# A change to a kernel

A Trainium2 kernel in Tile for eight cores. Each change is traced through the code before it is run; then its result is given, and at the end why.

## The inputs

From the reference program:

~~~python
D_MODEL = 1024
BATCH = 1
SEQ = 256
DEPTH = 2
HEAD_DIM = 64
D_MIX = D_MODEL
RET_HEADS = D_MIX // 4 // HEAD_DIM
RET_W = RET_HEADS * HEAD_DIM
SWA_HEADS = D_MIX // 2 // HEAD_DIM
SWA_KV_HEADS = 2
SWA_GROUP = SWA_HEADS // SWA_KV_HEADS
SWA_W = SWA_HEADS * HEAD_DIM
SWA_KV_W = SWA_KV_HEADS * HEAD_DIM
CONV_CH = D_MIX - RET_W - SWA_W
CONV_GROUPS = 4
CONV_GROUP_DIM = CONV_CH // CONV_GROUPS
CONV_WIDTH = 31
WINDOW = 128
BLOCK = 128
RET_CHUNK = 128
ROPE_THETA = 500000.0
ROPE_DIM = HEAD_DIM // 4
RET_ROPE_THETA = 10000.0
D_FF = 256 * ((8 * D_MODEL // 3 + 255) // 256)
N_EXPERTS = 8
TOP_K = 2
D_FF_EXPERT = 7 * D_MODEL // 2
EPS = 1e-6
NEG_INF = -1e30
N_DENSE = (DEPTH + 1) // 2
N_MOE = DEPTH // 2
D_IN = 4 * RET_W + SWA_W + 2 * SWA_KV_W + 2 * CONV_CH
SPLITS = [RET_W, 2 * RET_W, 3 * RET_W, 4 * RET_W, 4 * RET_W + SWA_W,
          4 * RET_W + SWA_W + SWA_KV_W, 4 * RET_W + SWA_W + 2 * SWA_KV_W]
_drawn_inputs = setup_float32
def setup_float32(seed: int = 0) -> dict:
    key = jax.random.key(0)
    ks = jax.random.split(key, 24)
    f32 = jnp.float32
    def nrm(k, shape, scale):
        return jax.random.normal(k, shape, f32) * scale
    return {
        "x": nrm(ks[0], (BATCH, SEQ, D_MODEL), 1.0),
        "norm_mix_g": 1.0 + nrm(ks[1], (DEPTH, D_MODEL), 0.02),
        "w_in": nrm(ks[2], (DEPTH, D_MODEL, D_IN), D_MODEL ** -0.5),
        "ret_gn_g": 1.0 + nrm(ks[3], (DEPTH, RET_W), 0.02),
        "attn_sinks": nrm(ks[4], (DEPTH, SWA_HEADS), 0.5),
        "conv_dw_w": nrm(ks[5], (DEPTH, CONV_WIDTH, CONV_CH), CONV_WIDTH ** -0.5),
        "conv_dw_b": nrm(ks[6], (DEPTH, CONV_CH), 0.02),
        "conv_ln_g": 1.0 + nrm(ks[7], (DEPTH, CONV_CH), 0.02),
        "conv_ln_b": nrm(ks[8], (DEPTH, CONV_CH), 0.02),
        "conv_pw_w": nrm(ks[9], (DEPTH, CONV_GROUPS, CONV_GROUP_DIM, CONV_GROUP_DIM), CONV_GROUP_DIM ** -0.5),
        "w_out": nrm(ks[10], (DEPTH, D_MIX, D_MODEL), D_MIX ** -0.5),
        "norm_ffn_g": 1.0 + nrm(ks[11], (DEPTH, D_MODEL), 0.02),
        "ffn_w_gate": nrm(ks[12], (N_DENSE, D_MODEL, D_FF), D_MODEL ** -0.5),
        "ffn_w_up": nrm(ks[13], (N_DENSE, D_MODEL, D_FF), D_MODEL ** -0.5),
        "ffn_w_down": nrm(ks[14], (N_DENSE, D_FF, D_MODEL), D_FF ** -0.5),
        "moe_router": nrm(ks[15], (N_MOE, D_MODEL, N_EXPERTS), D_MODEL ** -0.5),
        "moe_w_gate": nrm(ks[16], (N_MOE, N_EXPERTS, D_MODEL, D_FF_EXPERT), D_MODEL ** -0.5),
        "moe_w_up": nrm(ks[17], (N_MOE, N_EXPERTS, D_MODEL, D_FF_EXPERT), D_MODEL ** -0.5),
        "moe_w_down": nrm(ks[18], (N_MOE, N_EXPERTS, D_FF_EXPERT, D_MODEL), D_FF_EXPERT ** -0.5),
        "final_norm_g": 1.0 + nrm(ks[19], (D_MODEL,), 0.02),
    }
def setup_float32(seed=0):
    import zlib
    import numpy as np
    out = dict(_drawn_inputs(seed))
    spreads = {}
    factors = {'ret_gn_g': 13.156,
     'attn_sinks': 8.801,
     'conv_ln_b': 3.444,
     'final_norm_g': 22.808,
     'conv_dw_b': 2.795,
     'conv_ln_g': 4.72,
     'norm_ffn_g': 3.585}
    for name, (base, spread) in spreads.items():
        noise = np.random.default_rng([zlib.crc32(name.encode()), seed]).standard_normal(out[name].shape)
        drawn = base * np.exp(spread * noise) if base else spread * noise
        out[name] = __import__('jax').numpy.asarray(drawn.astype(out[name].dtype))
    for name, factor in factors.items():
        out[name] = (out[name] * factor).astype(out[name].dtype)
    return out
def setup_inputs():
    return {k: jnp.asarray(v).astype(jnp.bfloat16) for k, v in setup_float32(0).items()}
~~~

## The kernel

This version passes the check below.

~~~python
import numpy as np
import concourse.bass as bass
from concourse import mybir
BF = mybir.dt.bfloat16
F32 = mybir.dt.float32
F16 = mybir.dt.float16
ALU = mybir.AluOpType
ACT = mybir.ActivationFunctionType
AX = mybir.AxisListType
CORES = ("core_a", "core_b", "hbm")
GROUPS = [list(range(8))]
WARM = 7
EPS = 1e-6
DH = 64
FFL = 352
FE = 3584
def input_shard_spec():
    return {
        "moe_w_gate": (None, CORES, None, None),
        "moe_w_up": (None, CORES, None, None),
        "moe_w_down": (None, CORES, None, None),
        "ffn_w_gate": (None, None, CORES),
        "ffn_w_up": (None, None, CORES),
        "ffn_w_down": (None, CORES, None),
    }
def _rope(theta, rot, half):
    inv = 1.0 / (theta ** (np.arange(half, dtype=np.float64) / half))
    ang = np.arange(256, dtype=np.float64)[None, :] * inv[:, None]
    c = np.ones((DH, 256))
    s = np.zeros((DH, 256))
    c[:half], c[half:rot] = np.cos(ang), np.cos(ang)
    s[:half], s[half:rot] = -np.sin(ang), np.sin(ang)
    return c, s
def _constants():
    cr, sr = _rope(10000.0, 64, 32)
    cs, ss = _rope(500000.0, 16, 8)
    cos = np.concatenate([cr, cs], 0)
    sin = np.concatenate([sr, ss], 0)
    perm = np.zeros((128, 128))
    for d in range(64):
        perm[(d + 32) % 64, d] = 1.0
        perm[64 + ((d + 8) % 16 if d < 16 else d), 64 + d] = 1.0
    p = np.arange(128)
    decay = np.zeros((4, 128, 256))
    for h in range(4):
        lg = np.log(1.0 - 2.0 ** (-5.0 - h))
        rel = np.arange(256)[None, :] - p[:, None]
        decay[h] = np.where(rel >= 0, np.exp(np.maximum(rel, 0) * lg) / 8, 0.0)
    mask = np.zeros((128, 256))
    mask[:, :128] = np.where(p[None, :] > p[:, None], 0.0, -8e30)
    mask[:, 128:] = np.where(p[None, :] <= p[:, None], 0.0, -8e30)
    upper = (p[:, None] < p[None, :]).astype(np.float64)
    rev = np.zeros((128, 32))
    for s in range(31):
        rev[30 - s, s] = 1.0
    jmask = np.zeros((128, 32))
    seli = np.zeros((128, 32))
    for j in range(4):
        jmask[32 * j:32 * j + 32, j::4] = 0.5
        seli[32 * j:32 * j + 32] = np.eye(32)
    iota = np.broadcast_to(np.arange(128)[None, :], (128, 128))
    bfc = np.concatenate([np.eye(128), perm, mask[:, 128:], mask, upper, rev, jmask, seli, iota, np.ones((128, 128))], 1)
    rot = np.concatenate([cos, perm @ sin], 1)
    decay = np.concatenate([decay, decay[:, :, :128]], 2)
    return bfc.astype(mybir.dt.np(BF)), rot.astype(np.float32), decay.astype(np.float32)
def kernel(tc, ins, outs):
    nc = tc.nc
    out = outs[0]
    bfc_np, rot_np, decay_np = _constants()
    bfc_d = nc.inline_tensor(bfc_np, name="c_bf")
    rot_d = nc.inline_tensor(rot_np, name="c_rot")
    decay_d = nc.inline_tensor(decay_np, name="c_decay")
    eid_d = nc.inline_tensor(np.arange(8, dtype=np.float32).reshape(8, 1), name="c_eid")
    pid = nc.sync.partition_id()
    gid = nc.gpsimd.partition_id()
    par = pid % 2
    head = pid // 2
    kvh = pid // 4
    from contextlib import ExitStack
    es = ExitStack()
    with es:
        const = es.enter_context(tc.sbuf_pool(name="const", bufs=1))
        big = es.enter_context(tc.sbuf_pool(name="big", bufs=1))
        keep = es.enter_context(tc.sbuf_pool(name="keep", bufs=1))
        psum = es.enter_context(tc.psum_pool(name="psum", bufs=8))
        early = ExitStack()
        work = two = early.enter_context(tc.sbuf_pool(name="early", bufs=1))
        def bank(shape, dt=F32, name="bank"):
            return psum.tile(shape, dt, tag="bank", name=name)
        def after(dma, gate):
            tc.add_manual_dep(dma.ins, gate.ins.name, mybir.DependencyInfo(mybir.DependencyClass.Sync, mybir.DependencyReason.DATA), reason="load pacing")
        def order(later, first):
            tc.add_manual_dep(later.ins, first.ins.name, mybir.DependencyInfo(mybir.DependencyClass.NoSync, mybir.DependencyReason.DATA), reason="issue order")
        def chain(*ins_):
            for a, b in zip(ins_, ins_[1:]):
                order(b, a)
        NB = bfc_np.shape[1]
        permf = const.tile([128, 128], F32, name="permf")
        cb = const.tile([128, NB], BF, name="cb")
        rot = const.tile([128, 512], F32, name="rot")
        decay = const.tile([128, 384], F32, name="decay")
        xin = work.tile([128, 2, 1024], BF, name="xin")
        xv = ins["x"][0].rearrange("(n p) d -> p n d", p=128)
        nc.sync.dma_start(out=xin[:, 0, :], in_=xv[:, 0, :])
        nc.scalar.dma_start(out=cb[:, 0:128], in_=bfc_d[:, 0:128])
        nc.sync.dma_start(out=xin[:, 1, :], in_=xv[:, 1, :])
        g8 = const.tile([8, 128], BF, name="g8")
        nc.scalar.dma_start(out=g8[:], in_=ins["norm_mix_g"][0].rearrange("(k p) -> k p", p=128))
        def load_win(l, gate=None):
            w = two.tile([128, 8, 480], BF, name="win", bufs=2)
            src = ins["w_in"][l].rearrange("(k p) c -> p k c", p=128)
            with nc.allow_non_contiguous_dma(reason="column shards"):
                def put(o, n, off):
                    d = nc.sync.dma_start(out=w[:, :, o:o + n], in_=src[:, :, bass.ds(off, n)])
                    if gate is not None:
                        after(d, gate)
                put(416, 32, pid * 32 + 1792)
                put(448, 32, pid * 32 + 2048)
                put(0, 64, head * 64)
                put(64, 64, pid * 64 + 1024)
                put(128, 64, head * 64 + 256)
                put(192, 64, kvh * 64 + 1536)
                put(320, 64, kvh * 64 + 1664)
                put(256, 32, pid * 32 + 512)
                put(288, 32, (pid + 1 - par * 2) * 32 + 512)
                put(384, 32, pid * 32 + 768)
            return w
        win = [load_win(0), None]
        nc.sync.dma_start(out=rot[:], in_=rot_d[:, :])
        nc.sync.dma_start(out=cb[:, 128:NB], in_=bfc_d[:, 128:NB])
        nc.sync.dma_start(out=decay[:], in_=decay_d[bass.ds(head, 1), :, :].rearrange("h p c -> (h p) c"))
        xsh = work.tile([128, 2, 128], BF, name="xsh")
        ident = cb[:, 0:128]
        perm = cb[:, 128:256]
        mask = cb[:, 256:640]
        upper = cb[:, 640:768]
        rev = cb[:, 768:800]
        jmask = cb[:, 800:832]
        seli = cb[:, 832:864]
        iota = cb[:, 864:992]
        ones = cb[:, 992:1120]
        cos, sin = rot[:, 0:256], rot[:, 256:512]
        onesf = const.tile([128, 128], F32, name="onesf")
        nc.vector.memset(onesf[:], 1.0)
        wz = const.tile([128, 256], BF, name="wz")
        nc.vector.memset(wz[:], 0.0)
        wps = bank([128, 256], name="warm")
        for _ in range(16):
            nc.tensor.matmul(wps[:], lhsT=wz[:, 0:128], rhs=wz[:], start=True, stop=True)
        identf = const.tile([128, 128], F32, name="identf")
        nc.vector.tensor_copy(identf[:], ident)
        id16 = const.tile([128, 128], F16, name="id16")
        nc.vector.tensor_copy(id16[:], ident)
        perm16 = const.tile([128, 128], F16, name="perm16")
        perm_i = [nc.vector.tensor_copy(permf[:], perm), nc.vector.tensor_copy(perm16[:], perm)]
        mhalf = const.tile([128, 8], F32, name="mhalf")
        nc.vector.memset(mhalf[:], -0.5)
        def load_small(l, gate=None, pgate=None):
            p = {}
            def ld(eng, **kw):
                d = eng.dma_start(**kw)
                t = gate if eng is nc.sync else pgate
                if t is not None:
                    after(d, t)
            p["wcat"] = two.tile([128, 1024], F16, name="wcat", bufs=2)
            p["wst"] = two.tile([96, 1024], BF, name="wst")
            p["wo_cv"] = two.tile([64, 1024], BF, name="wo_cv", bufs=1)
            p["pw"] = two.tile([32, 64], BF, name="pw", bufs=2)
            p["dww"] = two.tile([31, 32], BF, name="dww", bufs=2)
            p["dwb"] = two.tile([1, 32], BF, name="dwb", bufs=2)
            p["par1"] = two.tile([128, 4], BF, name="par1", bufs=2)
            p["sk"] = two.tile([128, 1], BF, name="sk", bufs=2)
            nc.vector.memset(p["par1"][:], 0.0)
            with nc.allow_non_contiguous_dma(reason="small parameters"):
                g = nc.gpsimd
                ld(g, out=p["dww"][:], in_=ins["conv_dw_w"][l, :, bass.ds(gid * 32, 32)])
                ld(g, out=p["dwb"][:], in_=ins["conv_dw_b"][l:l + 1, bass.ds(gid * 32, 32)])
                ld(g, out=p["sk"][:], in_=ins["attn_sinks"][l:l + 1, bass.ds(gid, 1)].to_broadcast([128, 1]))
                ld(g, out=p["pw"][:], in_=ins["conv_pw_w"][l].rearrange("g c d -> (g c) d")[bass.ds(gid * 32, 32), :])
                ld(g, out=p["par1"][64:96, 0:1], in_=ins["ret_gn_g"][l, bass.ds(gid * 32, 32)].unsqueeze(1))
                ld(g, out=p["par1"][96:128, 1:2], in_=ins["conv_ln_g"][l, bass.ds(gid * 32, 32)].unsqueeze(1))
                ld(g, out=p["par1"][96:128, 2:3], in_=ins["conv_ln_b"][l, bass.ds(gid * 32, 32)].unsqueeze(1))
                ld(nc.sync, out=p["wst"][0:64, :], in_=ins["w_out"][l, bass.ds(pid * 64 + 256, 64), :])
                ld(nc.sync, out=p["wst"][64:96, :], in_=ins["w_out"][l, bass.ds(pid * 32, 32), :])
                ld(nc.sync, out=p["wo_cv"][:], in_=ins["w_out"][l, bass.ds(head * 64 + 768, 64), :])
            return p
        def prep_small(p, gate):
            order_ = []
            dw4 = two.tile([31, 4, 32], BF, name="dw4", bufs=2)
            order_.append(nc.vector.tensor_copy(dw4[:], p["dww"][:].unsqueeze(1).to_broadcast([31, 4, 32])))
            p["par"] = two.tile([128, 4], F32, name="par", bufs=2)
            p["parh"] = two.tile([128, 4], F32, name="parh", bufs=2)
            p["sink"] = two.tile([128, 1], F32, name="sink", bufs=2)
            p["nsink"] = two.tile([128, 1], F32, name="nsink", bufs=2)
            ps = bank([128, 32], name="dwp")
            p["dwp"] = nc.tensor.matmul(ps[:], lhsT=dw4[:].rearrange("p j c -> p (j c)"), rhs=rev[0:31, :], start=True, stop=True)
            w3 = two.tile([128, 32], F32, name="w3", bufs=2)
            nc.vector.tensor_tensor(w3[:], ps[:], jmask, op=ALU.mult)
            wv = two.tile([128, 8], F32, name="wv", bufs=2)
            nc.vector.tensor_reduce(wv[:], w3[:].rearrange("p (q j) -> p q j", j=4), axis=AX.X, op=ALU.add)
            p["dg"] = two.tile([128, 8, 32], F16, name="dg", bufs=2)
            nc.vector.tensor_tensor(p["dg"][:], wv[:].unsqueeze(2).to_broadcast([128, 8, 32]), seli.unsqueeze(1).to_broadcast([128, 8, 32]), op=ALU.mult)
            order_.append(nc.vector.tensor_copy(p["par"][:], p["par1"][:]))
            order_.append(nc.vector.tensor_scalar(p["parh"][:], p["par1"][:], 0.5, None, op0=ALU.mult))
            order_.append(nc.vector.tensor_copy(p["sink"][:], p["sk"][:]))
            order_.append(nc.vector.tensor_scalar(p["nsink"][:], p["sk"][:], -1.0, None, op0=ALU.mult))
            for o in order_:
                order(o, gate)
        def prep_wcat(p):
            nc.gpsimd.tensor_copy(p["wcat"][0:96, :], p["wst"][:])
            pt = bank([64, 32], BF, name="pwt")
            p["pwt"] = nc.tensor.transpose(pt[:], p["pw"][:], ident[0:32, 0:32])
            pwT = two.tile([64, 32], BF, name="pwT", bufs=2)
            nc.vector.tensor_copy(pwT[:], pt[:])
            for hh in range(2):
                pf = bank([128, 512], name="pwf")
                p["pf"] = nc.tensor.matmul(pf[96:128, :], lhsT=pwT[:], rhs=p["wo_cv"][:, hh * 512:(hh + 1) * 512], start=True, stop=True)
                nc.scalar.activation(p["wcat"][96:128, hh * 512:(hh + 1) * 512], pf[96:128, :], ACT.Copy, scale=0.5)
        def gcol(src):
            t = const.tile([128, 1], BF, name="gc%d" % len(gcols))
            tf = const.tile([128, 1], F32, name="gf%d" % len(gcols))
            with nc.allow_non_contiguous_dma(reason="gain column"):
                nc.sync.dma_start(out=t[:], in_=src.unsqueeze(1))
            gcol_i.append(nc.vector.tensor_copy(tf[:], t[:]))
            gcols.append(tf)
            return tf
        gcols = []
        gcol_i = []
        def rstd_chain(ssq):
            ms = keep.tile([128, 2], F32, name="ms")
            nc.vector.tensor_scalar(ms[:], ssq, 1.0 / 1024, EPS, op0=ALU.mult, op1=ALU.add)
            r = keep.tile([128, 2], F32, name="rstd")
            i = nc.gpsimd.tensor_tensor(r[:], ms[:], mhalf[:, 0:2], op=ALU.pow)
            return r, i
        def rstd_bcast(r):
            dg = two.tile([128, 2, 128], F32, name="rdiag")
            for n in range(2):
                i = nc.vector.tensor_scalar(dg[:, n, :], identf[:], r[:, n:n + 1], None, op0=ALU.mult)
            while perm_i:
                order(perm_i.pop(), i)
            ps = bank([128, 256], name="rb")
            nc.tensor.matmul(ps[:], lhsT=onesf[:], rhs=dg[:].rearrange("p n t -> p (n t)"), start=True, stop=True)
            rb = two.tile([128, 256], F32, name="rbs")
            nc.scalar.copy(rb[:], ps[:])
            return ps, rb
        def mixer(l, hT, r, p, lo=None):
            w = win[l]
            parts = [hT] if lo is None else [hT, lo]
            HP = F16 if lo is None else F32
            zc = bank([64, 256], name="zc")
            for k in range(8):
                nc.tensor.matmul(zc[:], lhsT=w[:, k, 416:480], rhs=hT[:, k, :], start=(k == 0), stop=(k == 7))
            zq = [bank([128, 256], name="zq%d" % a) for a in range(2)]
            for a in range(2):
                for k in range(8):
                    nc.tensor.matmul(zq[a][:], lhsT=w[:, k, a * 128:(a + 1) * 128], rhs=hT[:, k, :], start=(k == 0), stop=(lo is None and k == 7))
                if a == 0 and lo is None:
                    rbp, rb = rstd_bcast(r)
            if lo is not None:
                prep_small(p, last)
                for a in range(2):
                    for k in range(8):
                        i = nc.tensor.matmul(zq[a][:], lhsT=w[:, k, a * 128:(a + 1) * 128], rhs=lo[:, k, :], start=False, stop=(k == 7))
                    if a == 0:
                        rbp, rb = rstd_bcast(r)
            zv = [bank([128, 160], name="zv%d" % n) for n in range(2)]
            for n in range(2):
                for i, h in enumerate(parts):
                    for k in range(8):
                        vend = nc.tensor.matmul(zv[n][:], lhsT=h[:, k, n * 128:(n + 1) * 128], rhs=w[:, k, 256:416], start=(i + k == 0), stop=(h is parts[-1] and k == 7))
                        if l == 0 and n + i + k == 0:
                            order(vend, p["dwp"])
                if n == 0:
                    vend0 = vend
                    if l == 0:
                        prep_wcat(p)
            cosr = two.tile([128, 256], F32, name="cosr", tag="cosr")
            sinr = two.tile([128, 256], F32, name="sinr", tag="sinr")
            cga = two.tile([64, 256], F32, name="cga")
            cth = two.tile([32, 256], F32, name="cth")
            hs = two.tile([128, 288], F16, name="hs")
            nc.gpsimd.memset(hs[:, 0:36], 0.0)
            nc.vector.tensor_tensor(cga[:], zc[:], rb[0:64, :], op=ALU.mult)
            nc.scalar.activation(cth[:], cga[32:64, :], ACT.Tanh, scale=0.5)
            nc.vector.scalar_tensor_tensor(hs[0:32, 32:288], cth[:], 1.0, cga[0:32, :], op0=ALU.add, op1=ALU.mult)
            for j in range(1, 4):
                (nc.gpsimd if j == 3 else nc.vector).tensor_copy(hs[32 * j:32 * j + 32, 32 + j:288], hs[0:32, 32:288 - j])
            nc.vector.tensor_tensor(sinr[:], rbp[:], sin, op=ALU.mult)
            nc.vector.tensor_tensor(cosr[:], rbp[:], cos, op=ALU.mult)
            t1 = two.tile([128, 512], HP, name="t1_%d" % l, tag="t1")
            t2 = two.tile([128, 512], HP, name="t2_%d" % l, tag="t2")
            qk = two.tile([128, 512], HP, name="qk_%d" % l, tag="qk")
            for a in range(2):
                c = slice(a * 256, (a + 1) * 256)
                nc.vector.tensor_tensor(t2[:, c], zq[a][:], sinr[:], op=ALU.mult)
                nc.vector.tensor_tensor(t1[:, c], zq[a][:], cosr[:], op=ALU.mult)
                qp = bank([128, 256], name="qp")
                if lo is None:
                    i = nc.tensor.matmul(qp[:], lhsT=perm16[:], rhs=t2[:, c], start=True, stop=False)
                    order(i, vend)
                    nc.tensor.matmul(qp[:], lhsT=id16[:], rhs=t1[:, c], start=False, stop=True)
                    nc.scalar.copy(qk[:, c], qp[:])
                else:
                    i = nc.tensor.matmul(qp[:], lhsT=permf[:], rhs=t2[:, c], start=True, stop=True)
                    order(i, p["pf"] if a else vend0)
                    nc.vector.tensor_tensor(qk[:, c], t1[:, c], qp[:], op=ALU.add)
            cps = bank([128, 2, 32], name="cps")
            for n in range(2):
                nc.tensor.matmul(cps[:, n, :], lhsT=ones[0:1, :], rhs=p["dwb"][:], start=True, stop=False)
                for q in range(8):
                    o = 32 + 128 * n - 4 * q
                    nc.tensor.matmul(cps[:, n, :], lhsT=hs[:, o:o + 128], rhs=p["dg"][:, q, :], start=False, stop=(q == 7))
            cpay = two.tile([128, 12], F32, name="cpay")
            for n in range(2):
                nc.vector.bn_stats(cpay[:, 6 * n:6 * n + 6], cps[:, n, :])
            crec = two.tile([128, 8, 12], F32, name="crec")
            with tc.collective(replica_groups=GROUPS, shared_outs=[crec[:]], sems=1) as cc:
                (rs,) = cc.sems
                inc = cc.remote_dma_broadcast_einops(crec[:], cpay[:], remote_sem=rs, repeat="R p f -> S p R f")
                cc.wait_inc(rs, inc, acquire=[crec[:]])
            ss = bank([128, 384], name="ss")
            order(nc.tensor.matmul(ss[:], lhsT=ident, rhs=mask, start=True, stop=False), vend)
            nc.tensor.matmul(ss[:, 0:128], lhsT=qk[64:128, 0:128], rhs=qk[64:128, 256:384], start=False, stop=False)
            nc.tensor.matmul(ss[:, 128:384], lhsT=qk[64:128, 128:256], rhs=qk[64:128, 256:512], start=False, stop=True)
            st = bank([128, 384], name="st")
            nc.tensor.matmul(st[:, 0:256], lhsT=qk[0:64, 256:384], rhs=qk[0:64, 0:256], start=True, stop=True)
            nc.tensor.matmul(st[:, 256:384], lhsT=qk[0:64, 384:512], rhs=qk[0:64, 128:256], start=True, stop=True)
            vr = two.tile([128, 2, 64], HP, name="vr_%d" % l, tag="vr")
            vs = two.tile([128, 2, 96], F16, name="vs")
            gth = two.tile([128, 2, 32], F32, name="gth")
            for n in range(2):
                nc.scalar.activation(vr[:, n, :], zv[n][:, 0:64], ACT.Copy, scale=r[:, n:n + 1])
                nc.scalar.activation(vs[:, n, :], zv[n][:, 64:160], ACT.Copy, scale=r[:, n:n + 1])
            nc.scalar.activation(gth[:], vs[:, :, 64:96], ACT.Tanh, scale=0.5)
            mx = two.tile([128, 2], F32, name="mx")
            nm = two.tile([128, 2], F32, name="nm")
            rsum = two.tile([128, 2], F32, name="rsum")
            es_ = two.tile([128, 2], F32, name="es")
            pr = two.tile([128, 384], F16, name="pr")
            blk = (slice(0, 128), slice(128, 384))
            for n in range(2):
                nc.vector.tensor_reduce(mx[:, n:n + 1], ss[:, blk[n]], axis=AX.X, op=ALU.max)
            nmi = nc.vector.tensor_scalar(nm[:], mx[:], -0.125, p["nsink"][:], op0=ALU.mult, op1=ALU.min)
            for n in range(2):
                nc.scalar.activation(pr[:, blk[n]], ss[:, blk[n]], ACT.Exp, scale=0.125, bias=nm[:, n:n + 1], accum_out=rsum[:, n:n + 1])
            nc.scalar.activation(es_[:], nm[:], ACT.Exp, bias=p["sink"][:])
            sm = two.tile([128, 384], HP, name="sm_%d" % l, tag="sm")
            order(nc.vector.tensor_tensor(sm[:], st[:], decay[:], op=ALU.mult), nmi)
            ycat = two.tile([128, 256], F16, name="ycat")
            den = two.tile([128, 2], F32, name="den")
            deni = nc.vector.tensor_tensor(den[:], rsum[:], es_[:], op=ALU.add)
            p["den"] = nc.vector.reciprocal(den[:], den[:])
            pn = two.tile([128, 384], F16, name="pn")
            for n in range(2):
                pni = nc.vector.tensor_scalar(pn[:, blk[n]], pr[:, blk[n]], den[:, n:n + 1], None, op0=ALU.mult)
            ro = bank([128, 2, 64], name="ro")
            nc.tensor.matmul(ro[:, 0, :], lhsT=sm[:, 0:128], rhs=vr[:, 0, :], start=True, stop=True)
            nc.tensor.matmul(ro[:, 1, :], lhsT=sm[:, 128:256], rhs=vr[:, 0, :], start=True, stop=False)
            roe = nc.tensor.matmul(ro[:, 1, :], lhsT=sm[:, 256:384], rhs=vr[:, 1, :], start=False, stop=True)
            ptp = bank([128, 384], F16, name="ptp")
            for i in range(3):
                x = nc.tensor.transpose(ptp[:, i * 128:(i + 1) * 128], pn[:, i * 128:(i + 1) * 128], id16[:])
                order(x, roe)
            pT = two.tile([128, 384], F16, name="pT")
            nc.scalar.copy(pT[:], ptp[:])
            ot = bank([64, 256], name="ot")
            nc.tensor.matmul(ot[:], lhsT=vs[:, 0, 0:64], rhs=pT[:, 0:256], start=True, stop=False)
            nc.tensor.matmul(ot[:, 128:256], lhsT=vs[:, 1, 0:64], rhs=pT[:, 256:384], start=False, stop=True)
            nc.scalar.copy(ycat[0:64, :], ot[:])
            bst = two.tile([128, 2, 6], F32, name="bst")
            def norm(stats, name):
                mv = two.tile([128, 2, 2], F32, name=name + "mv")
                for n in range(2):
                    nc.vector.bn_aggr(mv[:, n, :], stats(n))
                ve = two.tile([128, 2], F32, name=name + "ve")
                i = nc.vector.tensor_scalar(ve[:], mv[:, :, 1], EPS, None, op0=ALU.add)
                rs_ = two.tile([128, 2], F32, name=name + "rs")
                nc.gpsimd.tensor_tensor(rs_[:], ve[:], mhalf[:, 0:2], op=ALU.pow)
                return mv, rs_, i
            gs = two.tile([128, 2, 32], F32, name="gs")
            nc.vector.scalar_tensor_tensor(gs[:], gth[:], 1.0, vs[:, :, 64:96], op0=ALU.add, op1=ALU.mult)
            for n in range(2):
                nc.vector.bn_stats(bst[:, n, :], ro[:, n, :])
            mv, rr, reti = norm(lambda n: bst[:, n, :], "ret")
            cmv, crs, first = norm(lambda n: crec[:, :, 6 * n:6 * n + 6], "cv")
            chain(reti, first, deni)
            on = two.tile([128, 2, 32], F32, name="on")
            yr = two.tile([128, 2, 32], F16, name="yr")
            cn = two.tile([128, 2, 32], F16, name="cn")
            for n in range(2):
                oni_ = oni if n else pni
                oni = nc.vector.tensor_scalar(on[:, n, :], ro[:, n, 0:32], mv[:, n, 0:1], rr[:, n:n + 1], op0=ALU.subtract, op1=ALU.mult)
                order(oni, oni_)
            yri = nc.vector.tensor_tensor(yr[:], on[:], gs[:], op=ALU.mult)
            tp2 = bank([128, 256], F16, name="tp2")
            for n in range(2):
                nc.tensor.transpose(tp2[64:96, n * 128:(n + 1) * 128], yr[:, n, :], id16[:])
            for n in range(2):
                cni = nc.vector.tensor_scalar(cn[:, n, :], cps[:, n, :], cmv[:, n, 0:1], crs[:, n:n + 1], op0=ALU.subtract, op1=ALU.mult)
                order(cni, yri)
            tp = bank([128, 256], F16, name="tp")
            for n in range(2):
                nc.tensor.transpose(tp[96:128, n * 128:(n + 1) * 128], cn[:, n, :], id16[:])
            ct = two.tile([128, 256], F32, name="ct", tag="cosr")
            cu = two.tile([128, 256], F32, name="cu", tag="sinr")
            s = slice(96, 128)
            nc.scalar.activation(ct[s, :], tp[s, :], ACT.Tanh, scale=p["parh"][s, 1:2], bias=p["parh"][s, 2:3])
            cui = nc.vector.tensor_scalar(cu[s, :], tp[s, :], p["par"][s, 1:2], p["par"][s, 2:3], op0=ALU.mult, op1=ALU.add)
            order(cui, yri)
            nc.scalar.activation(ycat[64:96, :], tp2[64:96, :], ACT.Copy, scale=p["parh"][64:96, 0:1])
            p["last"] = nc.vector.scalar_tensor_tensor(ycat[s, :], ct[s, :], 1.0, cu[s, :], op0=ALU.add, op1=ALU.mult)
            pay = keep.tile([128, 8, 256], F16, name="pay")
            for i in range(4):
                po = bank([128, 2, 256], name="po")
                for j in range(2):
                    f = 2 * i + j
                    nc.tensor.matmul(po[:, j, :], lhsT=p["wcat"][:, f * 128:(f + 1) * 128], rhs=ycat[:], start=True, stop=True)
                if i % 2:
                    nc.vector.tensor_copy(pay[:, 2 * i:2 * i + 2, :], po[:])
                else:
                    nc.scalar.copy(pay[:, 2 * i:2 * i + 2, :], po[:])
            table(ACT.Silu, pay[:, 6, 0:1])
            return pay
        def table(func, dep):
            t = keep.tile([128, 1], F32, name="tbl")
            nc.scalar.activation(t[0:dep.shape[0], :], dep, func, scale=0.0)
        def warm(rhs, n):
            ps = bank([128, 256], name="warm")
            for _ in range(n):
                i = nc.tensor.matmul(ps[:], lhsT=id16[:], rhs=rhs, start=True, stop=True)
            return i
        def exchange_sum(pay):
            rec = keep.tile([128, 8, 256], F16, name="rec", tag="rec")
            with tc.collective(replica_groups=GROUPS, shared_outs=[rec[:]], sems=1) as cc:
                (rs,) = cc.sems
                inc = cc.remote_dma_broadcast_einops(rec[:], pay[:], remote_sem=rs, rearrange="R p S f -> S p R f")
                cc.wait_inc(rs, inc, acquire=[rec[:]])
            return rec
        def gather(shf, W):
            hf = keep.tile([128, 8, W], F32, name="hT", tag="hT")
            with tc.collective(replica_groups=GROUPS, shared_outs=[hf[:]], sems=1) as cc:
                (rs,) = cc.sems
                inc = cc.remote_dma_broadcast_einops(hf[:], shf[:], remote_sem=rs, repeat="R p f -> S p R f")
                cc.wait_inc(rs, inc, acquire=[hf[:]])
            ssq = keep.tile([128, 2], F32, name="ssqs")
            g1 = nc.vector.tensor_reduce(ssq[:], hf[:, :, 128:130].rearrange("p r f -> p f r"), axis=AX.X, op=ALU.add)
            r, g2 = rstd_chain(ssq[:])
            return hf, r, (g1, g2)
        def reduce_gather(pay, xres, gnext, router=None):
            W = 130 if router is None else 146
            ps = [bank([128, 128], name="sum%d" % n) for n in range(2)]
            for n in range(2):
                nc.tensor.matmul(ps[n][:], lhsT=identf[:], rhs=xres[:, n * 128:(n + 1) * 128], start=True, stop=False)
            i = warm(pay[:, 7, :], WARM)
            load_pieces(1, i)
            rec = exchange_sum(pay)
            sq = keep.tile([128, 256], BF, name="sq")
            shf = keep.tile([128, W], F32, name="sh", tag="sh")
            sh = shf[:].bitcast(F16)
            pq = bank([128, 2], name="ssq")
            if router is not None:
                plg = bank([128, 2, 8], name="plg")
                lo = keep.tile([128, 256], F16, name="shlo")
            for n in range(2):
                c = slice(n * 128, (n + 1) * 128)
                for k in range(8):
                    nc.tensor.matmul(ps[n][:], lhsT=id16[:], rhs=rec[:, k, c], start=False, stop=(k == 7))
            for n in range(2):
                c = slice(n * 128, (n + 1) * 128)
                nc.scalar.activation(sq[:, c], ps[n][:], ACT.Square)
                nc.vector.tensor_scalar(sh[:, c], ps[n][:], gnext[:], None, op0=ALU.mult)
                nc.tensor.matmul(pq[:, n:n + 1], lhsT=sq[:, c], rhs=ones[:, 0:1], start=True, stop=True)
                if router is not None:
                    nc.vector.scalar_tensor_tensor(lo[:, c], ps[n][:], gnext[:], sh[:, c], op0=ALU.mult, op1=ALU.subtract)
                    nc.tensor.matmul(plg[:, n, :], lhsT=sh[:, c], rhs=router, start=True, stop=False)
                    nc.tensor.matmul(plg[:, n, :], lhsT=lo[:, c], rhs=router, start=False, stop=True)
            done = nc.vector.tensor_copy(shf[:, 128:130], pq[:])
            if router is not None:
                done = nc.vector.tensor_copy(shf[:, 130:146], plg[:].rearrange("p n e -> p (n e)"))
            for n in range(2):
                order(nc.vector.tensor_copy(xres[:, n * 128:(n + 1) * 128], ps[n][:]), done)
            behind = warm(sh[:, 0:256], WARM)
            hf, r, gate = gather(shf, W)
            return hf, r, (behind, gate[1])
        gps = bank([128, 8], BF, name="g8t")
        nc.tensor.transpose(gps[:], g8[:], ident[0:8, 0:8])
        gT = const.tile([128, 8], F32, name="gT")
        nc.vector.tensor_copy(gT[:], gps[:])
        hf = keep.tile([128, 8, 130], F32, name="hT", tag="hT")
        hT = hf[:].bitcast(F16)
        ssq0 = keep.tile([128, 2], F32, name="ssqs")
        junk = keep.tile([128, 8, 256], F16, name="rec", tag="rec")
        hlo = work.tile([128, 8, 256], F16, name="hlo", tag="hlo")
        last = None
        tps = [bank([128, 4, 256], BF, name="xt%d" % h) for h in range(2)]
        for n in range(2):
            for k in range(8):
                nc.tensor.transpose(tps[k // 4][:, k % 4, n * 128:(n + 1) * 128], xin[:, n, k * 128:(k + 1) * 128], ident)
        for k in range(8):
            if k % 2:
                hi = nc.scalar.activation(hT[:, k, 0:256], tps[k // 4][:, k % 4, :], ACT.Copy, scale=gT[:, k:k + 1])
            else:
                nc.vector.tensor_scalar(hT[:, k, 0:256], tps[k // 4][:, k % 4, :], gT[:, k:k + 1], None, op0=ALU.mult)
        for n in range(2):
            order(nc.scalar.activation(junk[:, 0:4, :].rearrange("p a b -> p (a b)"), xin[:, n, :], ACT.Square, accum_out=ssq0[:, n:n + 1]), hi)
        r, _ = rstd_chain(ssq0[:])
        for k in range(8):
            last = nc.vector.scalar_tensor_tensor(hlo[:, k, :], tps[k // 4][:, k % 4, :], gT[:, k:k + 1], hT[:, k, 0:256], op0=ALU.mult, op1=ALU.subtract)
        xres = const.tile([128, 256], F32, name="xres")
        wg = big.tile([128, 8, FE], BF, name="wg")
        wu = big.tile([128, 8, FE], BF, name="wu")
        pieces = []
        for cblk in range(8):
            c = slice(cblk * 448, (cblk + 1) * 448)
            for wt, src in ((wg, ins["moe_w_gate"]), (wu, ins["moe_w_up"])):
                for q in range(2):
                    pieces.append((wt[:, 4 * q:4 * q + 4, c], src[0, 0, q * 512:q * 512 + 512, :].rearrange("(k p) f -> p k f", p=128)[:, :, c]))
        def load_pieces(n, gate):
            for _ in range(min(n, len(pieces))):
                o, i = pieces.pop(0)
                after(nc.sync.dma_start(out=o, in_=i), gate)
        p0 = load_small(0)
        nc.sync.dma_start(out=xsh[:], in_=xv[:, :, bass.ds(pid * 128, 128)])
        fg = work.tile([128, 8, FFL], BF, name="fg")
        fu = work.tile([128, 8, FFL], BF, name="fu")
        fd = work.tile([128, 3, 1024], BF, name="fd")
        nc.sync.dma_start(out=fg[:], in_=ins["ffn_w_gate"][0].rearrange("(k p) c -> p k c", p=128))
        nc.sync.dma_start(out=fu[:], in_=ins["ffn_w_up"][0].rearrange("(k p) c -> p k c", p=128))
        nc.sync.dma_start(out=fd[:, 0:2, :], in_=ins["ffn_w_down"][0, 0:256, :].rearrange("(k p) c -> p k c", p=128))
        nc.sync.dma_start(out=fd[0:96, 2, :], in_=ins["ffn_w_down"][0, 256:352, :])
        gffn0 = gcol(ins["norm_ffn_g"][0, bass.ds(pid * 128, 128)])
        gmix1 = gcol(ins["norm_mix_g"][1, bass.ds(pid * 128, 128)])
        gffn1 = gcol(ins["norm_ffn_g"][1, bass.ds(pid * 128, 128)])
        gfb = work.tile([128, 128], BF, name="gfb")
        gfin = const.tile([128, 128], F32, name="gfin")
        nc.sync.dma_start(out=gfb[:], in_=ins["final_norm_g"][bass.ds(pid * 128, 128)].unsqueeze(0).to_broadcast([128, 128]))
        wr_ = const.tile([128, 8], BF, name="router")
        eid = const.tile([128, 1], F32, name="eid")
        nc.sync.dma_start(out=wr_[:], in_=ins["moe_router"][0, bass.ds(pid * 128, 128), :])
        nc.sync.dma_start(out=eid[:], in_=eid_d[bass.ds(pid, 1), :].to_broadcast([128, 1]))
        gcol_i.append(nc.vector.tensor_copy(gfin[:], gfb[:]))
        pay = mixer(0, hT[:, :, 0:256], r, p0, hlo)
        xps = bank([128, 256], BF, name="xres_t")
        for n in range(2):
            nc.tensor.transpose(xps[:, n * 128:(n + 1) * 128], xsh[:, n, :], ident)
        nc.scalar.copy(xres[:], xps[:])
        for i in gcol_i:
            order(i, p0["last"])
        load_pieces(4, p0["den"])
        hf, r, gate = reduce_gather(pay, xres, gffn0)
        hT = hf[:].bitcast(F16)
        win[1] = load_win(1, gate[0])
        p1 = load_small(1, *gate)
        load_pieces(2, gate[0])
        at = work.tile([128, 3, 256], F16, name="at", tag="hlo")
        pos_ = [bank([128, 2, 256], name="po") for i in range(4)]
        rb = None
        for m in range(3):
            mm = 128 if m < 2 else 96
            gu = bank([128, 512], name="gu")
            for a, wt in enumerate((fg, fu)):
                for k in range(8):
                    nc.tensor.matmul(gu[0:mm, a * 256:(a + 1) * 256], lhsT=wt[:, k, m * 128:m * 128 + mm], rhs=hT[:, k, 0:256], start=(k == 0), stop=(k == 7))
            if rb is None:
                _, rb = rstd_bcast(r)
            gr = two.tile([128, 256], F32, name="gr", tag="t1")
            ur = two.tile([128, 256], F32, name="ur", tag="t2")
            sg = two.tile([128, 256], F32, name="sg", tag="qk")
            nc.vector.tensor_tensor(gr[0:mm, :], gu[0:mm, 0:256], rb[0:mm, :], op=ALU.mult)
            nc.scalar.activation(sg[0:mm, :], gr[0:mm, :], ACT.Silu)
            nc.vector.tensor_tensor(ur[0:mm, :], gu[0:mm, 256:512], rb[0:mm, :], op=ALU.mult)
            last = nc.vector.tensor_tensor(at[0:mm, m, :], sg[0:mm, :], ur[0:mm, :], op=ALU.mult)
        for m in range(3):
            mm = 128 if m < 2 else 96
            for f in range(8):
                nc.tensor.matmul(pos_[f // 2][:, f % 2, :], lhsT=fd[0:mm, m, f * 128:(f + 1) * 128], rhs=at[0:mm, m, :], start=(m == 0 and f % 2 == 0), stop=(m == 2 and f % 2 == 1))
        pay = keep.tile([128, 8, 256], F16, name="pay")
        for i in range(4):
            if i % 2:
                nc.vector.tensor_copy(pay[:, 2 * i:2 * i + 2, :], pos_[i][:])
            else:
                nc.scalar.copy(pay[:, 2 * i:2 * i + 2, :], pos_[i][:])
        table(ACT.Exp, at[0:96, 2, 0:1])
        prep_small(p1, last)
        prep_wcat(p1)
        hf, r, gate = reduce_gather(pay, xres, gmix1)
        hT = hf[:].bitcast(F16)
        load_pieces(6, gate[0])
        pay = mixer(1, hT[:, :, 0:256], r, p1)
        load_pieces(4, p1["den"])
        hf, r, gate = reduce_gather(pay, xres, gffn1, wr_[:])
        hT = hf[:].bitcast(F16)
        load_pieces(99, gate[0])
        early.close()
        wdp = work = es.enter_context(tc.sbuf_pool(name="late", bufs=1, reuse_waits="tile"))
        wd = wdp.tile([128, 28, 1024], BF, name="wd")
        for h in range(2):
            for i in range(4):
                after(nc.sync.dma_start(out=wd[:, 7 * i:7 * i + 7, h * 512:(h + 1) * 512], in_=ins["moe_w_down"][0, 0, i * 896:(i + 1) * 896, h * 512:(h + 1) * 512].rearrange("(k p) d -> p k d", p=128)), gate[0])
        lg = work.tile([128, 2, 8], F32, name="lg")
        nc.vector.tensor_reduce(lg[:].rearrange("p n e -> p (n e)"), hf[:, :, 130:146].rearrange("p r f -> p f r"), axis=AX.X, op=ALU.add)
        htok = work.tile([128, 2, 1024], F16, name="htok", tag="htok")
        for n in range(2):
            tps = bank([128, 1024], F16, name="tm")
            for k in range(8):
                tme = nc.tensor.transpose(tps[:, k * 128:(k + 1) * 128], hT[:, k, n * 128:(n + 1) * 128], id16[:])
            hte = nc.scalar.copy(htok[:, n, :], tps[:])
        top = work.tile([128, 2, 8], F32, name="top")
        tix = work.tile([128, 2, 8], mybir.dt.uint32, name="tix")
        for n in range(2):
            nc.vector.max(out=top[:, n, :], in_=lg[:, n, :])
            nc.vector.max_index(tix[:, n, :], top[:, n, :], lg[:, n, :])
        hit = work.tile([128, 2, 2], F32, name="hit")
        nc.vector.tensor_scalar(hit[:], tix[:, :, 0:2], eid[:], None, op0=ALU.is_equal)
        selb = work.tile([128, 2], BF, name="selb")
        nc.vector.tensor_tensor(selb[:], hit[:, :, 0], hit[:, :, 1], op=ALU.add)
        pp = bank([128, 2], name="pos")
        nc.tensor.matmul(pp[:, 0:1], lhsT=upper, rhs=selb[:, 0:1], start=True, stop=True)
        nc.tensor.matmul(pp[:, 1:2], lhsT=ones, rhs=selb[:, 0:1], start=True, stop=False)
        nc.tensor.matmul(pp[:, 1:2], lhsT=upper, rhs=selb[:, 1:2], start=False, stop=True)
        selr = work.tile([128, 2], F32, name="selr")
        nc.vector.tensor_tensor(selr[:], selb[:], r[:], op=ALU.mult)
        pos = work.tile([128, 2], F32, name="pos")
        nc.vector.tensor_copy(pos[:], pp[:])
        dlt = work.tile([128, 2], F32, name="dlt")
        nc.vector.tensor_tensor(dlt[:], top[:, :, 0], top[:, :, 1], op=ALU.subtract)
        nc.vector.tensor_tensor(dlt[:], dlt[:], r[:], op=ALU.mult)
        sg2 = work.tile([128, 2], F32, name="sg2")
        order(nc.scalar.activation(sg2[:], dlt[:], ACT.Tanh, scale=0.5), hte)
        CAP = 128
        acc = keep.tile([128, 8, 256], F16, name="pay")
        oh = work.tile([128, 2, CAP], F16, name="oh")
        ohg = work.tile([128, 2, CAP], F16, name="ohg")
        gate = work.tile([128, 2], F32, name="gate")
        hd = work.tile([128, 2], F32, name="hd")
        xg = work.tile([128, 8, CAP], F16, name="xg", tag="xg")
        ohT = work.tile([128, 256], F16, name="ohT")
        cnt = work.tile([128, 1], mybir.dt.int32, name="cnt")
        pc = bank([128, 1], name="cntp")
        for n in range(2):
            nc.tensor.matmul(pc[:], lhsT=ones, rhs=selb[:, n:n + 1], start=(n == 0), stop=(n == 1))
        def dispatch(src):
            for n in range(2):
                nc.vector.tensor_scalar(oh[:, n, :], iota, pos[:, n:n + 1], selr[:, n:n + 1], op0=ALU.is_equal, op1=ALU.mult)
            for hh in range(2):
                gp = bank([128, 4, CAP], name="gp")
                for k in range(4):
                    kk = hh * 4 + k
                    for n in range(2):
                        nc.tensor.matmul(gp[:, k, :], lhsT=src[:, n, kk * 128:(kk + 1) * 128], rhs=oh[:, n, :], start=(n == 0), stop=(n == 1))
                if hh:
                    nc.scalar.copy(xg[:, 4:8, :], gp[:])
                else:
                    nc.vector.tensor_copy(xg[:, 0:4, :], gp[:])
        def combine_rows():
            for n in range(2):
                nc.vector.tensor_scalar(ohg[:, n, :], iota, pos[:, n:n + 1], gate[:, n:n + 1], op0=ALU.is_equal, op1=ALU.mult)
            tp3 = bank([128, 256], F16, name="ohtp")
            for n in range(2):
                nc.tensor.transpose(tp3[:, n * 128:(n + 1) * 128], ohg[:, n, :], id16[:])
            nc.scalar.copy(ohT[:], tp3[:])
        def expert_up(actT):
            for m in range(28):
                gu = bank([128, 2, CAP], name="gu")
                for a, wt in enumerate((wg, wu)):
                    for k in range(8):
                        nc.tensor.matmul(gu[:, a, :], lhsT=wt[:, k, m * 128:(m + 1) * 128], rhs=xg[:, k, :], start=(k == 0), stop=(k == 7))
                sg = work.tile([128, CAP], F32, name="msg", bufs=3)
                nc.scalar.activation(sg[:], gu[:, 0, :], ACT.Silu)
                nc.vector.tensor_tensor(actT[:, m, :], sg[:], gu[:, 1, :], op=ALU.mult)
        def expert_down(actT, ys, add):
            for h in range(2):
                yp = [bank([128, 256], name="yp%d" % q) for q in range(2)]
                for m in range(28):
                    for q in range(2):
                        o = h * 512 + q * 256
                        nc.tensor.matmul(yp[q][:], lhsT=actT[:, m, :], rhs=wd[:, m, o:o + 256], start=(m == 0), stop=(m == 27))
                nc.scalar.copy(ys[:, h * 512:h * 512 + 256], yp[0][:])
                nc.vector.tensor_copy(ys[:, h * 512 + 256:h * 512 + 512], yp[1][:])
                for i in range(2 * h, 2 * h + 2):
                    po = bank([128, 2, 256], name="po")
                    for j in range(2):
                        f = 2 * i + j
                        nc.tensor.matmul(po[:, j, :], lhsT=ys[:, f * 128:(f + 1) * 128], rhs=ohT[:], start=True, stop=True)
                    o = acc[:, 2 * i:2 * i + 2, :]
                    if add:
                        nc.vector.tensor_tensor(o, po[:], o, op=ALU.add)
                    elif i % 2:
                        nc.vector.tensor_copy(o, po[:])
                    else:
                        nc.scalar.copy(o, po[:])
        dispatch(htok)
        nc.vector.tensor_tensor(hd[:], hit[:, :, 0], hit[:, :, 1], op=ALU.subtract)
        nc.vector.tensor_tensor(hd[:], hd[:], sg2[:], op=ALU.mult)
        nc.vector.tensor_tensor(gate[:], hd[:], selb[:], op=ALU.add)
        nc.vector.tensor_scalar(gate[:], gate[:], 0.5, None, op0=ALU.mult)
        combine_rows()
        nc.vector.tensor_copy(cnt[:], pc[:])
        actT = work.tile([128, 28, CAP], BF, name="actT", tag="htok")
        expert_up(actT)
        ys = work.tile([128, 1024], F16, name="ys", tag="ys")
        n_e = nc.values_load(cnt[0:1, 0:1], min_val=0, max_val=256)
        expert_down(actT, ys, False)
        with tc.If(n_e > CAP, preferred_fallthrough_block=False):
            more = keep.tile([128, 2, 1024], F16, name="more", tag="rec")
            for n in range(2):
                tps = bank([128, 1024], F16, name="tm")
                for k in range(8):
                    nc.tensor.transpose(tps[:, k * 128:(k + 1) * 128], hT[:, k, n * 128:(n + 1) * 128], id16[:])
                nc.scalar.copy(more[:, n, :], tps[:])
            nc.vector.tensor_scalar(pos[:], pos[:], -float(CAP), None, op0=ALU.add)
            dispatch(more)
            combine_rows()
            expert_up(actT)
            expert_down(actT, ys, True)
        fs = [bank([128, 128], name="fs%d" % n) for n in range(2)]
        for n in range(2):
            nc.tensor.matmul(fs[n][:], lhsT=xres[:, n * 128:(n + 1) * 128], rhs=identf[:], start=True, stop=False)
        warm(acc[:, 7, :], WARM)
        rec = exchange_sum(acc)
        shf = keep.tile([128, 130], F32, name="sh", tag="sh")
        sh = shf[:].bitcast(F16)
        sq = keep.tile([128, 256], BF, name="sq")
        for n in range(2):
            for k in range(8):
                nc.tensor.matmul(fs[n][:], lhsT=rec[:, k, n * 128:(n + 1) * 128], rhs=id16[:], start=False, stop=(k == 7))
            nc.scalar.activation(sq[:, 0:128], fs[n][:], ACT.Square, accum_out=shf[:, 128 + n:129 + n])
            nc.vector.tensor_tensor(sh[:, n * 128:(n + 1) * 128], fs[n][:], gfin[:], op=ALU.mult)
        hf, r, _ = gather(shf, 130)
        hv = hf[:].bitcast(F16)
        fin = work.tile([128, 2, 1024], BF, name="fin", tag="htok")
        for n in range(2):
            for h in range(2):
                o = fin[:, n, h * 512:(h + 1) * 512].rearrange("p (r f) -> p r f", r=4)
                i = hv[:, 4 * h:4 * h + 4, n * 128:(n + 1) * 128]
                if h * n:
                    nc.scalar.activation(o, i, ACT.Copy, scale=r[:, n:n + 1])
                else:
                    nc.vector.tensor_scalar(o, i, r[:, n:n + 1], None, op0=ALU.mult)
            (nc.scalar if n else nc.sync).dma_start(out=out[0, n * 128:(n + 1) * 128, :], in_=fin[:, n, :])
~~~

## The check

Each version is built for the chip and then run in the instruction-level simulator with its race detector on. The run must end, and the outputs must be finite and agree with the reference within bounds. A version can fail by a data race, a semaphore race, a deadlock, NaN or inf, wrong values, a read of memory that it has not written, or a refusal by the build. The simulator fills memory that was never written with NaN and refuses most reads of bytes that still belong to an earlier tile. Tile gives a tile its slot at its first write; tiles of one tag take their slots in the order in which the code first writes them, while other ready work may be reordered; a deadlock over slots is found when the kernel is built.

## Change 1, to the kernel above

~~~diff
--- before.py
+++ after.py
@@ -700,6 +700,9 @@
         expert_up(actT)
         ys = work.tile([128, 1024], F16, name="ys", tag="ys")
         n_e = nc.values_load(cnt[0:1, 0:1], min_val=0, max_val=256)
+        fs = [bank([128, 128], name="fs%d" % n) for n in range(2)]
+        for n in range(2):
+            nc.tensor.matmul(fs[n][:], lhsT=xres[:, n * 128:(n + 1) * 128], rhs=identf[:], start=True, stop=False)
         expert_down(actT, ys, False)
         with tc.If(n_e > CAP, preferred_fallthrough_block=False):
             more = keep.tile([128, 2, 1024], F16, name="more", tag="rec")
@@ -713,10 +716,6 @@
             combine_rows()
             expert_up(actT)
             expert_down(actT, ys, True)
-        fs = [bank([128, 128], name="fs%d" % n) for n in range(2)]
-        for n in range(2):
-            nc.tensor.matmul(fs[n][:], lhsT=xres[:, n * 128:(n + 1) * 128], rhs=identf[:], start=True, stop=False)
-        warm(acc[:, 7, :], WARM)
         rec = exchange_sum(acc)
         shf = keep.tile([128, 130], F32, name="sh", tag="sh")
         sh = shf[:].bitcast(F16)
~~~

### Trace

1. Diff, in order.
 - Hunk 1: adds two `fs` tiles (tag `bank`, F32 [128,128], 512 bytes per partition, one padded bank each) and two opening matmuls of `xres` against `identf`, placed after `values_load` and before `expert_down(actT, ys, False)`.
 - Hunk 2: removes the same allocation and matmuls after the `If`, and removes `warm(acc[:, 7, :], WARM)`, a tile of the same tag with 7 matmuls.

2. Operands of the moved matmuls. `xres` is a `const` tile, last written by `order(nc.vector.tensor_copy(xres[:, n * 128:(n + 1) * 128], ps[n][:]), done)` in the third `reduce_gather`. Nothing in dispatch, the expert functions or the `If` writes it. `identf` is written once, at the start. Both are F32 in SBUF, and the output is [128,128] F32 in PSUM, legal for TensorE. The value read is the same at either place.

3. Does the longer life of `fs` exhaust the 8 banks in the first `expert_down`? The 28 `gu` tiles are first written before `fs`, and each is freed by its `Silu` and its product into `actT`. `pc` is read by `cnt`, and `pp` by `pos`, before this point.
 - With `fs0` and `fs1` held, 6 banks are left. h=0 takes yp0 and yp1, then po for i=0 and i=1: at most 4 more, 6 in all.
 - h=1 takes two yp and two po. If all four of the previous trip were still held, 2+4+2 makes 8, and the po after them wait for the old yp, whose copies to `ys` depend on nothing later.
 No wait in this stretch points at the release of `fs`.

4. Does slot choice force a later tile onto the bank of `fs0`? By strict rotation, `fs0` at 0 puts yp at 2 and 3, po at 4 and 5, yp at 6 and 7, and the next po back at 0. That po feeds `acc`, `acc` feeds `exchange_sum`, and `fs0` is read only afterwards, which would be a cycle. Slots, however, come from a pool of free slots, not from a fixed turn. The ninth tile takes any bank freed by yp or po, such as the first yp0 after `nc.scalar.copy(ys[...], yp[0][:])`. The cycle does not form.

5. The `If` body, with `fs` still open across it. `tm` (two tiles, each [128,1024] F16 = 2048 bytes, one bank), `gp` twice, `ohtp`, 28 `gu`, then yp and po again. The widest need at once is yp0, yp1 and one po: 3 of 6 banks. Every reader is inside the body (`more`, `xg`, `ohT`, `actT`, `ys`, `acc`), so each is freed there. If the branch is skipped, `fs` is untouched.

6. Can an intervening matmul spoil the open `fs` groups? Groups with `start=True` run in between: yp, po and, in the branch, gu and gp. The Trainium skill's PSUM page says such a matmul clears bits over its own 2 KiB bank on the quadrants it writes, and leaves the data. Each tile has its own bank while live, and no other matmul writes the `fs` banks. Their bits stay set over columns 0 to 127, so `lhsT=rec[:, k, ...]` with `start=False` adds for k=0, 3 and 7 alike. In the earlier text a whole collective already stood between opening and adding, so the open state is only longer.

7. What leaves with `warm`? Its output tile was never read. It read `acc[:, 7, :]`, which held no one else's write: `exchange_sum(acc)` itself reads all of `pay[:]`, so the copies and adds into `acc` are awaited there. PE pacing changes, not a value. The `rec` slot is shared with `more` (one slot); `more` is read by the second dispatch's `gp` matmuls, and its release orders the acquisition of `rec`. `warm` took no part in that.

8. Ends of the groups. For n=0 and n=1, eight adds, then ScalarE `Square` reads `fs[n]` and VectorE multiplies by `gfin`. Both readers follow the k=7 matmul by tile dependence, and two engines on one bank are serialized by Tile. n=0 and n=1 lie in separate banks, so no collision arises there.

9. Weighing. No wrong operand, lost wait or shared bank was found. The riskiest new access is the pair of `fs` banks held through `expert_down` and the branch; it is closed by the need of at most a few of the 6 remaining banks and by allocation from the free pool. Remaining doubt is a slot deadlock at build. A pass is forecast.

Verdict before the run: it passes the check (chance of passing: 87 in 100).

### Result

The version deadlocked.

~~~text
concourse.bass_interp.DeadlockException: Deadlock detected!
Tile tm_1988 (needed by I-1986, BassTileConditionalBlock from kernel.py::707) is waiting for a slot of tag 'bank' of pool 'psum' (bufs=8); only 2 of that tag's slots are held (by fs0_1846, fs1_1847), but this control-flow block can't start until as many are free as its body uses.
If the tiles on a line above must be live at the same time, raise bufs= for their tag or give some of them another tag.
Core 0, ins I-2734, InstRemoteDMABroadcastHostgenTriggerAnt from kernel.py::434 deadlocked waiting for instruction I-1997, InstTensorCopy from kernel.py::713 to start in instruction I-2734
Core 0, ins I-2736, InstRemoteDMABroadcastHostgenTriggerAnt from kernel.py::436 deadlocked waiting for instruction I-2660, InstTensorTensor from kernel.py::687 to complete in instruction I-2736
Core 0, ins I-2736, InstRemoteDMABroadcastHostgenTriggerAnt from kernel.py::436 deadlocked waiting for instruction I-2664, InstTensorTensor from kernel.py::687 to complete in instruction I-2736
Core 0, ins I-2736, InstRemoteDMABroadcastHostgenTriggerAnt from kernel.py::436 deadlocked waiting for instruction I-2734, InstRemoteDMABroadcastHostgenTriggerAnt from kernel.py::434 to complete in instruction I-2736
Core 0, ins I-2736, InstRemoteDMABroadcastHostgenTriggerAnt from kernel.py::436 deadlocked waiting for instruction I-1997, InstTensorCopy from kernel.py::713 to start in instruction I-2736
Core 0, ins I-2737, InstRemoteWaitInc from kernel.py::437 deadlocked waiting for instruction I-2736, InstRemoteDMABroadcastHostgenTriggerAnt from kernel.py::436 to complete in instruction I-2737
Core 0, ins I-2737, InstRemoteWaitInc from kernel.py::437 deadlocked waiting for ins
~~~

## Trying a fix

The message says that the `tc.If` block at line 707 cannot start: its body's first `bank` tile, `tm`, needs as many free slots as the body uses, while `fs0` and `fs1` hold 2 of 8. Six are therefore not enough. Steps 3 to 5 counted only tiles live together and missed this rule of the block. The hoisted `fs` allocation set it off: both groups stay open until the adds of `rec`, which follow `exchange_sum(acc)`, and its trigger at 434 waits for line 713 inside the block. That closes a cycle; the message is cut later. The repair tried here empties both banks before the `If` and still transposes `xres` early. `xres` has no other reader, so it can take the result back. `bufs=8` already fills PSUM, and reserving two banks would starve other stages.

~~~diff
--- before.py
+++ after.py
@@ -703,5 +703,6 @@
         fs = [bank([128, 128], name="fs%d" % n) for n in range(2)]
         for n in range(2):
-            nc.tensor.matmul(fs[n][:], lhsT=xres[:, n * 128:(n + 1) * 128], rhs=identf[:], start=True, stop=False)
+            nc.tensor.matmul(fs[n][:], lhsT=xres[:, n * 128:(n + 1) * 128], rhs=identf[:], start=True, stop=True)
+            nc.vector.tensor_copy(xres[:, n * 128:(n + 1) * 128], fs[n][:])
         expert_down(actT, ys, False)
         with tc.If(n_e > CAP, preferred_fallthrough_block=False):
@@ -717,4 +718,5 @@
             expert_up(actT)
             expert_down(actT, ys, True)
+        fs = [bank([128, 128], name="fs%d" % n) for n in range(2)]
         rec = exchange_sum(acc)
         shf = keep.tile([128, 130], F32, name="sh", tag="sh")
@@ -723,7 +725,9 @@
         for n in range(2):
             for k in range(8):
-                nc.tensor.matmul(fs[n][:], lhsT=rec[:, k, n * 128:(n + 1) * 128], rhs=id16[:], start=False, stop=(k == 7))
-            nc.scalar.activation(sq[:, 0:128], fs[n][:], ACT.Square, accum_out=shf[:, 128 + n:129 + n])
-            nc.vector.tensor_tensor(sh[:, n * 128:(n + 1) * 128], fs[n][:], gfin[:], op=ALU.mult)
+                nc.tensor.matmul(fs[n][:], lhsT=rec[:, k, n * 128:(n + 1) * 128], rhs=id16[:], start=(k == 0), stop=(k == 7))
+            xs = xres[:, n * 128:(n + 1) * 128]
+            nc.vector.tensor_tensor(xs, fs[n][:], xs, op=ALU.add)
+            nc.scalar.activation(sq[:, 0:128], xs, ACT.Square, accum_out=shf[:, 128 + n:129 + n])
+            nc.vector.tensor_tensor(sh[:, n * 128:(n + 1) * 128], xs, gfin[:], op=ALU.mult)
         hf, r, _ = gather(shf, 130)
         hv = hf[:].bitcast(F16)
~~~

Each early `fs` bank is released by its copy into `xres`, which waits for nothing after it, so all 8 slots can be free before the `If`. The late `fs` tiles are first written after the exchange. No SBUF is added, and the residual joins once in F32 through one PSUM and one SBUF input. Left over are a rounding difference from the changed order of the sum and a fault after the branch that the deadlock hid; both look small. Chance of passing: 93 in 100.

The patched version passed the check.

The pass confirms that emptying both `fs` banks before the `tc.If` removes the deadlock and keeps the values within bounds; the patched version was not run on a chip. For the check it cures the fault. It gives up the groups left open across the exchange and adds a VectorE sum behind them. "`xres` has no other reader" holds only from here on: each `reduce_gather` reads it earlier. That two reserved banks "would starve other stages" was not tested.

## Why change 1 failed

The rule that decides the case comes from the message: a conditional block starts only when as many slots of a tag are free as its body uses. The body writes 41 tiles of the tag `bank`. How many free slots that makes the block ask for is not printed. It is more than the 6 left, and it cannot be more than 8, because the kernel above has the same body and passes with `bufs=8`.

Before the change these lines were protected by their place: `fs` was opened behind the block, so none of its banks was held when the block had to start.

On a chip. The build stops while the instructions are being ordered, so no program exists and nothing reaches a chip.

The trace in hindsight. Step 5 went wrong: "The widest need at once is yp0, yp1 and one po: 3 of 6 banks." It assumed that the body takes slots one by one, as straight-line code does. The reservation rule is printed only in the message. What the code did show was a body of 41 `bank` tiles against `bufs=8`, two held tiles whose readers stand behind the block, and a block that feeds those readers through `acc`.

Step 5's "If the branch is skipped, `fs` is untouched" does not help: the wait is for the block to start. Step 3's "No wait in this stretch points at the release of `fs`" holds for the first `expert_down` but stops short of the block that follows. Step 4 found the way back from `acc` through `exchange_sum` to `fs0`, then dismissed it by slot choice alone without asking about the conditional. Step 9 rests on the same count, "at most a few of the 6 remaining banks", though it did name a slot deadlock as the remaining doubt.

The patched version shows that the early transpose of `xres` was never the obstacle; holding its banks across the block was.

To carry over. When a change makes a tile live across a `tc.If`, count how many tiles of its tag the body writes against `bufs` less those held, not only the peak live at once, and check whether the held tile's release depends on the block. A count above what is left is a warning and not yet a fault: the patched version also writes 41 `bank` tiles in the body and passes, since none of the 8 slots has to stay held until the block has run. The deadlock needs both: too few free slots for the block, and a held slot that is released only after the block.
